# A change to a kernel

A Trainium2 kernel in Tile for eight cores. Each change is traced through the code before it is run; then its result is given, and at the end why.

## The inputs

From the reference program:

~~~python
D_MODEL = 1024
BATCH = 1
SEQ = 512
DEPTH = 1
RET_HEADS = 4
RET_DK = 256
RET_DV = 512
RET_QK = RET_HEADS * RET_DK
RET_V = RET_HEADS * RET_DV
RET_CHUNK = 128
ROPE_BASE = 10000.0
LRU_WIDTH = 1536
LRU_BLOCKS = 8
LRU_BLOCK = LRU_WIDTH // LRU_BLOCKS
CONV_WIDTH = 4
LRU_C = 8.0
N_GROUPS = 4
EXPERTS_PER_GROUP = 8
N_EXPERTS = N_GROUPS * EXPERTS_PER_GROUP
TOP_K = 2
D_EXPERT = 512
MOE_ROWS = 128
IN_WIDTHS = (RET_QK, RET_QK, RET_V, RET_V, LRU_WIDTH, LRU_WIDTH, 2 * D_MODEL)
LN_EPS = 1e-5
DEEPNORM_ALPHA = (2.0 * DEPTH) ** 0.25
DEEPNORM_BETA = (8.0 * DEPTH) ** -0.25
kernel_name = 'hybrid_retention_rglru_hmoe_deepnorm'
~~~

The reference program's inputs, by name, type and shape, before any split over the cores:

~~~text
x: bfloat16 [1, 512, 1024]
w_in: bfloat16 [1, 1024, 11264]
b_merge: bfloat16 [1, 2048]
conv_w: bfloat16 [1, 4, 1536]
conv_b: bfloat16 [1, 1536]
w_rg_r: bfloat16 [1, 8, 192, 192]
b_rg_r: bfloat16 [1, 1536]
w_rg_i: bfloat16 [1, 8, 192, 192]
b_rg_i: bfloat16 [1, 1536]
lru_lambda: bfloat16 [1, 1536]
w_ret_o: bfloat16 [1, 2048, 1024]
w_lru_o: bfloat16 [1, 1536, 1024]
w_out: bfloat16 [1, 1024, 1024]
ln1_g: bfloat16 [1, 1024]
ln1_b: bfloat16 [1, 1024]
w_group: bfloat16 [1, 1024, 4]
b_group: bfloat16 [1, 4]
w_exp_router: bfloat16 [1, 1024, 32]
b_exp_router: bfloat16 [1, 32]
w_e_gate: bfloat16 [1, 32, 1024, 512]
w_e_up: bfloat16 [1, 32, 1024, 512]
w_e_down: bfloat16 [1, 32, 512, 1024]
ln2_g: bfloat16 [1, 1024]
ln2_b: bfloat16 [1, 1024]
~~~

## The kernel

This version passes the check below. Parts that the changes do not touch are left out, as marked.

~~~python
import numpy as np
import ml_dtypes
import concourse.bass as bass
from concourse import mybir
from concourse.libnrt import CoreAddress, logical_to_physical_core_id
from concourse.replica_groups import get_dma_mask_from_physical
A = mybir.AluOpType
AF = mybir.ActivationFunctionType
F32 = mybir.dt.float32
BF = mybir.dt.bfloat16
U32 = mybir.dt.uint32
X = mybir.AxisListType.X
AX = ("core_a", "core_b", "hbm")
GROUPS = [list(range(8))]
ALPHA = 2.0 ** 0.25
EPS = 1e-5
CAP = 64
FIVE = [mybir.EngineType.PE, mybir.EngineType.Activation, mybir.EngineType.DVE, mybir.EngineType.Pool, mybir.EngineType.SP]
GELU = AF.Gelu_apprx_tanh
def input_shard_spec():
    return {
        "w_e_gate": (None, AX, None, None),
# ... lines 23 to 33 left out
    }
def _decay():
    half = 128
    inv = 10000.0 ** (-np.arange(half, dtype=np.float64) / half)
    n = np.arange(512, dtype=np.float64)
    ang = (np.arange(512, dtype=np.float32)[None, :] * inv.astype(np.float32)[:, None]).astype(np.float64)
    cos, sin = np.cos(ang), np.sin(ang)
    lg = [np.log1p(-(2.0 ** (-5.0 - h))) for h in range(4)]
    return n, cos, sin, lg
def _own_queries(b):
    t = np.arange(512)
    return t[(t // 8) % 2 == b]
def _q_tables():
    n, cos, sin, lg = _decay()
    out = np.zeros((8, 128, 2, 256))
    for c in range(8):
        up = np.exp(lg[c // 2] * n)[None, :]
        own = _own_queries(c % 2)
        out[c, :, 0], out[c, :, 1] = (cos * up)[:, own], (sin * up)[:, own]
    return out.astype(ml_dtypes.bfloat16)
def _k_tables():
    n, cos, sin, lg = _decay()
    out = np.zeros((4, 128, 2, 512))
    for h in range(4):
        dn = np.exp(-lg[h] * n)[None, :] / 16.0
        out[h, :, 0], out[h, :, 1] = cos * dn, sin * dn
    return out.astype(ml_dtypes.bfloat16)
def _mask_tables():
    m = np.arange(128)
    out = np.zeros((2, 128, 64))
    for b in range(2):
        out[b] = m[:, None] <= _own_queries(b)[:64][None, :]
    return out.astype(ml_dtypes.bfloat16)
def _consts_bf():
    p = np.arange(128)
    ident = np.eye(128)
# ... lines 70 to 79 left out
    parts = [ident, ustrict, ones, 0.5 * e16, e32b.reshape(128, 64), iota, 0.5 * e32, a_hi * ident, (ALPHA - a_hi) * ident]
    return np.concatenate(parts, axis=1).astype(ml_dtypes.bfloat16)
def _consts_f32():
    p = np.arange(128)
    avg = (p[:, None] % 64 == p[None, :] % 64) * 0.5
    avg4 = (p[:, None] % 32 == p[None, :] % 32) * 0.25
    res = np.zeros((128, 2, 2, 2, 16))
    for h in range(2):
# ... lines 88 to 93 left out
    iota32 = np.broadcast_to(np.arange(32)[None, :], (128, 32))
    return np.concatenate([np.eye(128), avg, avg4, res.reshape(128, 128), iota32, sgn], axis=1).astype(ml_dtypes.bfloat16)
def _consts_rows():
    p = np.arange(128)
    out = np.zeros((4, 256))
    for q in range(4):
        out[q, 0:128] = p // 32 == q
        out[q, 128:256] = p // 64 == q
    return out.astype(ml_dtypes.bfloat16)
def kernel(tc, ins, outs):
    nc = tc.nc
    pe, ve, ac, gp, sy = nc.tensor, nc.vector, nc.scalar, nc.gpsimd, nc.sync
# ... lines 106 to 111 left out
    rw_d = nc.inline_tensor(_consts_rows(), name="consts_rows")
    ei_d = nc.inline_tensor(np.broadcast_to(np.arange(32, dtype=np.float32).reshape(8, 1, 4), (8, 128, 4)).copy(), name="expert_ids")
    pid = sy.partition_id()
    head = pid // 2
# ... lines 116 to 119 left out
    with ExitStack() as st:
        cp = st.enter_context(tc.sbuf_pool(name="const", bufs=1))
        wp = st.enter_context(tc.sbuf_pool(name="wts", bufs=1))
        ps = st.enter_context(tc.psum_pool(name="ps", bufs=8))
        def bank(dt=F32, w=512, name="ps"):
            return ps.tile([128, w], dt, name=name, tag="ps")
        SD = mybir.DependencyInfo(mybir.DependencyClass.Sync, mybir.DependencyReason.DATA)
        ND = mybir.DependencyInfo(mybir.DependencyClass.NoSync, mybir.DependencyReason.DATA)
        def after(inst, ref):
            tc.add_manual_dep(inst.ins, ref.ins.name, SD)
        rows = cp.tile([10, 192], BF, name="rows")
        for i, nm in ((7, "lru_lambda"), (5, "b_rg_r"), (6, "b_rg_i")):
            ac.dma_start(out=rows[i : i + 1, :], in_=ins[nm][:, :])
        gp.dma_start(out=rows[0:4, :], in_=ins["conv_w"][0])
        gp.dma_start(out=rows[4:5, :], in_=ins["conv_b"][:, :])
        gp.dma_start(out=rows[8:10, 0:128], in_=ins["b_merge"][0].rearrange("(a d) -> a d", a=2))
        idt = cp.tile([128, 128], BF, name="idt")
# ... lines 137 to 139 left out
        xs = ap_.tile([128, 4, 1024], BF, name="xs", tag="T8a")
        for k in range(4):
            sy.dma_start(out=xs[:, k, :], in_=x_d[128 * k : 128 * k + 128, :])
        wl = wp.tile([128, 8, 512], BF, name="wl", tag="E5")
        sy.dma_start(out=wl[:, :, 0:256], in_=w_in[:, :, bass.ds(6144 + 192 * pid, 256)])
        sy.dma_start(out=wl[:, :, 256:512], in_=w_in[:, :, bass.ds(7680 + 192 * pid, 256)])
        wqk = wp.tile([128, 2, 8, 256], BF, name="wqk", tag="W0")
        wv = wp.tile([128, 8, 512], BF, name="wv", tag="W1")
        wg = wp.tile([128, 8, 512], BF, name="wg", tag="W2")
        wmt = wp.tile([128, 2, 8, 256], BF, name="wmt", tag="W3")
# ... lines 150 to 156 left out
        wrg = wp.tile([128, 2, 192], BF, name="wrg")
        wrg1 = wp.tile([128, 2, 192], BF, name="wrg1")
        gp.memset(wrg1[64:128], 0.0)
        for a, nm in enumerate(("w_rg_r", "w_rg_i")):
            sy.dma_start(out=wrg[:, a, :], in_=ins[nm][0, 0, 0:128, :])
            sy.dma_start(out=wrg1[0:64, a, :], in_=ins[nm][0, 0, 128:192, :])
        sy.dma_start(out=kt, in_=kt_d[bass.ds(head, 1), :, :, :].rearrange("o p a n -> p (o a) n"))
        sy.dma_start(out=qt, in_=qt_d[bass.ds(pid, 1), :, :, :].rearrange("o p a n -> p (o a) n"))
# ... lines 165 to 168 left out
        wlo = wp.tile([128, 1024], BF, name="wlo")
        wlo1 = wp.tile([128, 1024], BF, name="wlo1")
# ... lines 171 to 173 left out
        cbt = cp.tile([128, 688], BF, name="cbt")
# ... lines 175 to 182 left out
        wro = wp.tile([128, 4, 1024], BF, name="wro")
        sy.dma_start(out=wro[:], in_=ins["w_ret_o"][0].rearrange("(h t p) n -> h p t n", h=4, p=128)[bass.ds(head, 1)].rearrange("o p t n -> p (o t) n"))
        xo = cp.tile([128, 512], BF, name="xo")
# ... lines 186 to 189 left out
        wo_ = [wp.tile([128, 4, 1024], BF, name=f"wo{i}", tag=f"W{4 + i}") for i in range(2)]
        cf = cp.tile([128, 128 * 4 + 35], F32, name="cf")
        cfb = ap_.tile([128, 128 * 4 + 35], BF, name="cfb", tag="tg")
# ... lines 193 to 195 left out
        lnp = cp.tile([128, 2, 512], BF, name="lnp")
        lnq = cp.tile([128, 2, 256], BF, name="lnq")
        for i in range(2):
            sy.dma_start(out=wo_[i][:], in_=ins["w_out"][0, 512 * i : 512 * i + 512].rearrange("(c p) n -> p c n", p=128))
        identf = cf[:, 0:128]
        avg = cf[:, 128:256]
        avg4 = cf[:, 256:384]
        rsel = cf[:, 384:512].rearrange("p (h u m) -> p h u m", h=2, u=2)
        iota32 = cf[:, 512:544]
        sgn = cf[:, 544:547]
        wrt = cp.tile([128, 8, 36], BF, name="wrt")
        gp.dma_start(out=wrt[:, :, 0:4], in_=ins["w_group"][0].rearrange("(c p) n -> p c n", p=128))
        gp.dma_start(out=wrt[:, :, 4:36], in_=ins["w_exp_router"][0].rearrange("(c p) n -> p c n", p=128))
        rbias = cp.tile([64, 36], BF, name="rbias")
        gp.dma_start(out=rbias[:, 0:4], in_=ins["b_group"][0, :].partition_broadcast(64))
        gp.dma_start(out=rbias[:, 4:36], in_=ins["b_exp_router"][0, :].partition_broadcast(64))
        gbr = cp.tile([16, 128], BF, name="gbr")
        for a, nm in enumerate(("ln1_g", "ln1_b")):
            gp.dma_start(out=gbr[8 * a : 8 * a + 8, :], in_=ins[nm][0].rearrange("(c p) -> c p", p=128))
        eid = cp.tile([128, 4], F32, name="eid")
        sy.dma_start(out=eid[:], in_=ei_d[bass.ds(pid, 1), :, :].rearrange("o p e -> p (o e)"))
# ... lines 217 to 219 left out
        def load_expert(i, ref=None):
            nm, e = order[i]
            w_ = wp.tile([128, 8, 512] if nm != "d" else [128, 4, 1024], BF, name=f"e{nm}{e}", tag=f"E{i}" if i < 6 else f"W{i - 6}")
            d_ = sy.dma_start(out=w_[:], in_=ins[srcs[nm]][0, e].rearrange("(c p) n -> p c n", p=128))
            if len(wdma) >= 2:
                after(d_, wdma[-2])
            if ref is not None:
                after(d_, ref)
            wdma.append(d_)
            wexp[nm, e] = w_
        for i in range(3):
            load_expert(i)
        ioe = cp.tile([128, 64, 16], BF, name="ioe")
        gp.tensor_copy(out=ioe[:], in_=iota.unsqueeze(2).to_broadcast([128, 64, 16]))
        wz = cp.tile([128, 512], BF, name="wz")
        ve.memset(wz[:], 0.0)
        def warm(n, behind=None):
            p_ = bank()
            for i in range(n):
                m_ = pe.matmul(p_[:], lhsT=wz[:, 0:128], rhs=wz[:], start=True, stop=True)
                if behind is not None:
                    tc.add_manual_dep(m_.ins, behind.ins.name, ND)
            return m_
        wtab = cp.tile([128, 2], F32, name="wtab")
        ac.preload_act_table_set("natural_log_exp_and_others")
        warm(7)
        xT = ap_.tile([128, 8, 512], BF, name="xT", tag="T8b")
        for k in range(4):
# ... lines 248 to 251 left out
            if k != 1:
                ve.tensor_copy(out=xT[:, :, 128 * k : 128 * k + 128], in_=src)
            else:
                ac.copy(out=xT[:, :, 128 * k : 128 * k + 128], in_=src)
        par = cp.tile([128, 2, 12], F32, name="par")
        ve.memset(par[:, 1, :], 0.5)
# ... lines 258 to 260 left out
        ve.tensor_copy(out=par[:, 0, 0:10], in_=pp0[:, 0:10])
        ve.tensor_copy(out=par[0:64, 1, 0:8], in_=pp0[0:64, 16:24])
        hb = cp.tile([128, 2, 5], F32, name="hb")
        ve.tensor_scalar(out=hb[:], in0=par[:, :, 5:10], scalar1=0.5, scalar2=None, op0=A.mult)
        lam = par[:, :, 7]
        spt = cp.tile([128, 2, 8], F32, name="spt")
        ab_, ee, w1p, lnw, wm1, rc, y0, cc = (spt[:, :, i] for i in range(8))
        ac.activation(out=ab_, in_=lam, func=AF.Abs)
        ac.activation(out=ee, in_=ab_, func=AF.Exp, scale=-1.0)
        ve.tensor_scalar(out=w1p, in0=ee, scalar1=1.0, scalar2=None, op0=A.add)
        ac.activation(out=lnw, in_=w1p, func=AF.Ln)
        ve.tensor_scalar(out=wm1, in0=w1p, scalar1=1.0, scalar2=1e-30, op0=A.subtract, op1=A.max)
        ve.reciprocal(out=rc, in_=wm1)
        ve.tensor_tensor(out=y0, in0=lnw, in1=ee, op=A.mult)
        ve.tensor_tensor(out=y0, in0=y0, in1=rc, op=A.mult)
        ve.tensor_scalar(out=wm1, in0=lam, scalar1=-1.0, scalar2=0.0, op0=A.mult, op1=A.max)
        ve.tensor_tensor(out=y0, in0=y0, in1=wm1, op=A.add)
        cpos = cp.tile([128, 2], F32, name="cpos")
        cneg = cp.tile([128, 2], F32, name="cneg")
        ve.tensor_scalar(out=cpos[:], in0=y0, scalar1=4.0, scalar2=None, op0=A.mult)
        ve.tensor_scalar(out=cneg[:], in0=y0, scalar1=-4.0, scalar2=None, op0=A.mult)
        lp = []
        for t in range(3):
            p_ = bank()
            for c in range(8):
                st_, sp_ = c == 0, c == 7
                if t == 1:
                    pe.matmul(p_[0:64, :], lhsT=wl[:, c, 128:192], rhs=xT[:, c, :], start=st_, stop=sp_)
                    pe.matmul(p_[64:128, :], lhsT=wl[:, c, 384:448], rhs=xT[:, c, :], start=st_, stop=sp_)
                else:
                    pe.matmul(p_[:], lhsT=wl[:, c, 128 * t : 128 * t + 128], rhs=xT[:, c, :], start=st_, stop=sp_)
            lp.append(p_)
        PT = (128, 64)
        u_ps = (lp[0][:, :], lp[1][0:64, :])
# ... lines 295 to 297 left out
        for t in range(2):
            P = PT[t]
            acc = ap_.tile([P, 512], F32, name=f"uc{t}")
# ... lines 301 to 306 left out
            b_ = ap_.tile([128, 512], BF, name=f"ucb{t}")
            if t == 1:
                gp.memset(b_[64:128], 0.0)
            ac.copy(out=b_[0:P], in_=acc[:])
            uc.append(acc), ucb.append(b_)
        for t in range(2):
            if t == 0:
                gt = ap_.tile([128, 4, 512], F32, name="gt", tag="T8d")
            ac.activation(out=gt[0 : PT[t], t, :], in_=g_ps[t], func=GELU)
            gl.append(gt[0 : PT[t], t, :])
        xTq = ap_.tile([128, 8, 256], BF, name="xTq", tag="xTq")
        for c in range(8):
# ... lines 319 to 322 left out
        gs = ap_.tile([128, 8, 2, 4, 16], BF, name="gs", tag="gs")
# ... lines 324 to 332 left out
        gr = ap_.tile([128, 8, 128], BF, name="gr")
# ... lines 334 to 340 left out
        def rope(w_, rhs, N, tab, nm):
            raw = ap_.tile([128, 2, N], BF, name=f"{nm}raw", tag="rt" if nm == "k" else "qraw")
            p2 = [bank(), bank()] if N == 512 else [bank()] * 2
            for t in range(2):
                o_ = p2[t][:, 0:N] if N == 512 else p2[t][:, N * t : N * t + N]
                for c in range(8):
                    pe.matmul(o_, lhsT=w_[:, c, 128 * t : 128 * t + 128], rhs=rhs[:, c, :], start=c == 0, stop=c == 7)
                if N == 512:
                    ac.copy(out=raw[:, t, :], in_=o_)
            if N != 512:
                ac.copy(out=raw[:], in_=p2[0][:].rearrange("p (t n) -> p t n", t=2))
            rot = ap_.tile([128, 2, N], BF, name=f"{nm}rot")
            t1 = ap_.tile([128, 4, N], BF, name=f"{nm}tmp", tag="tmp")
# ... lines 354 to 357 left out
            ve.tensor_tensor(out=rot[:, 1, :], in0=t1[:, 2, :], in1=t1[:, 1, :], op=A.add)
            return rot
        kr = rope(wk, xT, 512, kt, "k")
        tha = ap_.tile([128, 4, 512], F32, name="tha", tag="T8a")
        th = [[tha[0 : PT[t], 2 * t + a, :] for a in range(2)] for t in range(2)]
        for t in range(2):
            P = PT[t]
            for a in range(2):
                p_ = bank()
                sl = slice(0, 128) if t == 0 else slice(128, 192)
                pe.matmul(p_[0:P, :], lhsT=wrg[:, a, sl], rhs=ucb[0][:], start=True, stop=False)
                pe.matmul(p_[0:P, :], lhsT=wrg1[:, a, sl], rhs=ucb[1][:], start=False, stop=True)
                ac.activation(out=th[t][a], in_=p_[0:P, :], func=AF.Tanh, scale=0.5, bias=hb[0:P, t, a : a + 1])
        av, tv = [], []
        for t in range(2):
            P = PT[t]
            t_ = gt[0:P, 2 + t, :]
            ac.activation(out=t_, in_=th[t][0], func=AF.Tanh, scale=cpos[0:P, t : t + 1], bias=cpos[0:P, t : t + 1])
            tv.append(t_)
        for t in range(2):
            P = PT[t]
            a_ = ap_.tile([P, 512], F32, name=f"a{t}")
            ac.activation(out=a_[:], in_=th[t][0], func=AF.Exp, scale=cneg[0:P, t : t + 1], bias=cneg[0:P, t : t + 1])
            av.append(a_)
        for t in range(2):
            P = PT[t]
# ... lines 384 to 394 left out
            l_ = ap_.tile([128, 512], BF, name=f"lru{t}")
            if t == 1:
                gp.memset(l_[64:128], 0.0)
            ve.tensor_tensor(out=l_[0:P], in0=hs, in1=gl[t], op=A.mult)
            lru.append(l_)
        qr = rope(wq, xTq, 256, qt, "q")
        vs = ap_.tile([128, 4], F32, name="vs")
        vn = ap_.tile([128, 4], F32, name="vn")
        vc = ap_.tile([128, 4, 512], BF, name="vc")
        vr = ap_.tile([128, 4, 512], F32, name="vr", tag="T8c")
# ... lines 405 to 411 left out
        sg = ap_.tile([128, 4, 256], BF, name="sg")
        tg = ap_.tile([128, 4, 256], BF, name="tg", tag="tg")
        for u in range(2):
# ... lines 415 to 425 left out
            )
        def to_owner(recv_t, send_t, pat, stream=None, **sizes):
            with tc.collective(replica_groups=GROUPS, shared_outs=[recv_t], sems=1, stream=stream) as cc_:
                (recv,) = cc_.sems
                inc = cc_.remote_dma_broadcast_einops(recv_t, send_t, remote_sem=recv, rearrange=pat, sizes=sizes or None)
                cc_.wait_inc(recv, inc, acquire=[recv_t])
        sT = ap_.tile([128, 4, 256], BF, name="sT")
        for m in range(4):
            p_ = bank()
            N = 256 - 64 * m
# ... lines 436 to 438 left out
            if N > 64:
                ac.copy(out=sT[:, m, 64 * m + 64 : 256], in_=p_[:, 64:N])
        ls = ap_.tile([128, 4096], BF, name="ls", tag="T8d")
        lr = ap_.tile([128, 4096], BF, name="lr", tag="T8a")
        for k in range(4):
            for hh in range(2):
                p_ = bank()
                pe.matmul(p_[:], lhsT=lru[0][:, 128 * k : 128 * k + 128], rhs=wlo[:, 512 * hh : 512 * hh + 512], start=True, stop=False)
                pe.matmul(p_[:], lhsT=lru[1][:, 128 * k : 128 * k + 128], rhs=wlo1[:, 512 * hh : 512 * hh + 512], start=False, stop=True)
                o_ = ls[:, 1024 * k + 512 * hh : 1024 * k + 512 * hh + 512]
                if hh == 0:
                    ac.copy(out=o_, in_=p_[:])
                else:
                    ls_op = ve.tensor_copy(out=o_, in_=p_[:])
        load_expert(3, ls_op)
        to_owner(lr[:], ls[:], "R (S j) f -> S (R j) f")
        lnr = ap_.tile([4, 1792], BF, name="lnr", tag="tmp")
# ... lines 456 to 458 left out
        ac.dma_start(out=lrow, in_=rw_d[:, :])
        for a, nm in enumerate(("g", "b")):
            ac.dma_start(out=ln1r[:, a, :], in_=ins[f"ln1_{nm}"][0].rearrange("(h f) -> h f", h=2))
            ac.dma_start(out=ln2r[:, a, :], in_=ins[f"ln2_{nm}"][0].rearrange("(q f) -> q f", q=4))
        gbp = bank(BF, 1024)
        pe.transpose(gbp[:, 0:16], gbr[:], ident[0:16, 0:16])
        gbt = cp.tile([128, 2, 8], F32, name="gbt")
        gbb = cp.tile([128, 16], BF, name="gbb")
        ve.tensor_copy(out=gbb[:], in_=gbp[:, 0:16])
        ve.tensor_copy(out=gbt[:], in_=gbp[:, 0:16].rearrange("p (a c) -> p a c", a=2))
        wrg2 = cp.tile([128, 1, 8, 36], F32, name="wrg2")
        for a in range(1):
            gp.tensor_tensor(out=wrg2[:, a], in0=wrt[:], in1=gbt[:, a, :].unsqueeze(2).to_broadcast([128, 8, 36]), op=A.mult)
        rt = ap_.tile([128, 4, 256], BF, name="rt", tag="rt")
        sq = ap_.tile([128, 4, 256], BF, name="sq", tag="tg")
# ... lines 474 to 489 left out
        rs = ap_.tile([128, 2], F32, name="rs")
        mh = cp.tile([128, 8], F32, name="mh")
        ve.memset(mh[:], -0.5)
        ve.memset(mh[:, 4:8], 2.718281828459045)
        ve.tensor_scalar(out=rs[:], in0=pq[:, 0:2], scalar1=4.0 / 512.0, scalar2=4.0 * EPS, op0=A.mult, op1=A.add)
        rstd = ap_.tile([128, 2], F32, name="rstd")
        gp.tensor_tensor(out=rstd[:], in0=rs[:], in1=mh[:, 0:2], op=A.pow)
        rsd = ap_.tile([128, 2048], BF, name="rsd", tag="T8c")
        rr = ap_.tile([128, 2048], BF, name="rr", tag="T8b")
        for i in range(2):
            for hh in range(2):
                p_ = bank()
                for t in range(4):
                    pe.matmul(
                        p_[:], lhsT=rt[:, t, 128 * i : 128 * i + 128], rhs=wro[:, t, 512 * hh : 512 * hh + 512],
                        start=t == 0, stop=t == 3,
                    )
                o_ = rsd[:, 1024 * i + 512 * hh : 1024 * i + 512 * hh + 512]
                if hh == 0:
                    ac.activation(out=o_, in_=p_[:], func=AF.Copy, scale=rstd[:, i : i + 1])
                else:
                    rs_op = ve.tensor_scalar(out=o_, in0=p_[:], scalar1=rstd[:, i : i + 1], scalar2=None, op0=A.mult)
        for i in range(4, 7):
            load_expert(i, rs_op)
        rr_op = to_owner(rr[:], rsd[:], "R (k S j) f -> S (R k j) f", k=2, j=8)
        pcs = bank()
        for a in range(2):
            for c in range(8):
                pe.matmul(
                    pcs[0:64, 36 * a : 36 * a + 36], lhsT=gbb[:, 8 * a + c : 8 * a + c + 1].to_broadcast([128, 64]),
                    rhs=wrt[:, c, :], start=c == 0, stop=c == 7,
                )
        ncs = cp.tile([64, 36], F32, name="ncs")
        cst = cp.tile([64, 36], F32, name="cst")
        ncs_op = ve.tensor_scalar(out=ncs[:], in0=pcs[0:64, 0:36], scalar1=-1.0, scalar2=None, op0=A.mult)
        tc.add_manual_dep(ncs_op.ins, rs_op.ins.name, ND)
        ve.tensor_tensor(out=cst[:], in0=pcs[0:64, 36:72], in1=rbias[:], op=A.add)
        for a in range(2):
            p_ = bank()
            pe.matmul(p_[:], lhsT=lrow[0:2, 128:256], rhs=ln1r[:, a, :], start=True, stop=True)
            ac.copy(out=lnp[:, a, :], in_=p_[:])
        p_ = bank()
        for a in range(2):
            pe.matmul(p_[:, 256 * a : 256 * a + 256], lhsT=lrow[0:4, 0:128], rhs=ln2r[:, a, :], start=True, stop=True)
        ac.copy(out=lnq[:], in_=p_[:].rearrange("p (a f) -> p a f", a=2))
        warm(2)
        pL = bank()
        for c in range(8):
            for k in range(4):
                pe.matmul(
                    pL[:, 64 * c + 16 * k : 64 * c + 16 * k + 16], lhsT=lr[:, 1024 * k + 128 * c : 1024 * k + 128 * c + 128],
                    rhs=e16, start=True, stop=True,
                )
        m1 = ap_.tile([128, 8, 64], F32, name="m1", tag="a0")
        ve.scalar_tensor_tensor(
            out=m1[:], in0=grv[:, 1], scalar=1.0, in1=pL[:].rearrange("p (c t) -> p c t", c=8), op0=A.add, op1=A.mult
        )
        warm(4)
        mT = ap_.tile([128, 8, 64], BF, name="mT", tag="qraw")
        m2 = ap_.tile([128, 8, 64], F32, name="m2", tag="a1")
        for q in range(2):
            pR = bank()
            cs = slice(4 * q, 4 * q + 4)
            for c in range(4 * q, 4 * q + 4):
                for i in range(2):
                    pe.matmul(
                        pR[:, 64 * (c % 4) + 32 * i : 64 * (c % 4) + 32 * i + 32],
                        lhsT=rr[:, 1024 * i + 128 * c : 1024 * i + 128 * c + 128], rhs=e32, start=True, stop=True,
                    )
            m2_op = ve.scalar_tensor_tensor(
                out=m2[:, cs], in0=grv[:, 0, cs], scalar=1.0, in1=pR[:, 0:256].rearrange("p (c t) -> p c t", c=4),
                op0=A.add, op1=A.mult,
            )
            ve.tensor_tensor(out=mT[:, cs], in0=m1[:, cs], in1=m2[:, cs], op=A.add)
        epsc = cp.tile([128, 9], F32, name="epsc")
        ve.memset(epsc[:], 0.0)
        ve.memset(epsc[:, 1:2], EPS)
        def group_stats(zs, ng, mat, nm, behind=()):
            w_ = 3 if ng == 2 else 9
            p_ = bank()
            pe.matmul(p_[:, 0:w_], lhsT=mat, rhs=epsc[:, 0:w_], start=True, stop=False)
            s6 = cp.tile([128, 6 * len(zs)], F32, name=f"s6{nm}")
            mv = cp.tile([128, 10], F32, name=f"mv{nm}")
            if ng == 4:
                ve.memset(mv[:, 5:6], 1.0)
            for i, z in enumerate(zs):
                b_ = ve.bn_stats(out=s6[:, 6 * i : 6 * i + 6], in_=z)
                for ref in behind:
                    tc.add_manual_dep(b_.ins, ref.ins.name, ND)
            ve.bn_aggr(out=mv[:, 0:2], in_=s6[:])
            q_ = cp.tile([128, 12], F32, name=f"q_{nm}")
            if ng == 2:
                ve.tensor_tensor(out=mv[:, 2:3], in0=mv[:, 0:1], in1=sgn[:, 0:1], op=A.mult)
                pe.matmul(p_[:, 0:w_], lhsT=mat, rhs=mv[:, 0:w_], start=False, stop=True)
                ve.tensor_copy(out=q_[:, 0:w_], in_=p_[:, 0:w_])
                v_ = ve.scalar_tensor_tensor(out=q_[:, 10:11], in0=q_[:, 2:3], scalar=q_[:, 2:3], in1=q_[:, 1:2], op0=A.mult, op1=A.add)
            else:
                ve.tensor_tensor(
                    out=mv[:, 2:10].rearrange("p (a b) -> p a b", a=2)[:, :, 0:3], in0=mv[:, 0:1].unsqueeze(2).to_broadcast([128, 2, 3]),
                    in1=sgn.unsqueeze(1).to_broadcast([128, 2, 3]), op=A.mult,
                )
                pe.matmul(p_[:, 0:w_], lhsT=mat, rhs=mv[:, 0:w_], start=False, stop=True)
                ve.tensor_copy(out=q_[:, 0:w_], in_=p_[:, 0:w_])
                v_ = ve.scalar_tensor_tensor(
                    out=q_[:, 1:5], in0=q_[:, 1:5], scalar=1.0, in1=q_[:, 5:9], op0=A.mult, op1=A.mult, accum_out=q_[:, 10:11]
                )
            gp.tensor_tensor(out=q_[:, 11:12], in0=q_[:, 10:11], in1=mh[:, 0:1], op=A.pow)
            return q_[:, 0:1], q_[:, 11:12], v_
        xp = ap_.tile([128, 512], F32, name="xp", tag="uc1")
        pos_ = [bank(), bank()]
        for a in range(2):
            cs = slice(256 * a, 256 * a + 256)
            po = pos_[a][:, 0:256]
            for i in range(2):
                pe.matmul(po, lhsT=aI[i], rhs=xo[:, cs], start=i == 0, stop=False)
            for c in range(8):
                for h in range(2):
                    po_op = pe.matmul(
                        po[64 * h : 64 * h + 64, :], lhsT=mT[:, c, :],
                        rhs=wo_[c // 4][:, c % 4, 512 * h + 256 * a : 512 * h + 256 * a + 256], start=False, stop=c == 7,
                    )
            ac.copy(out=xp[:, cs], in_=po)
        warm(2, po_op)
        mu, rsd1, _ = group_stats([p_[:, 0:256] for p_ in pos_], 2, avg, "a")
        pt = bank()
        for c in range(4):
            pe.transpose(pt[:, 128 * c : 128 * c + 128], xp[:, 128 * c : 128 * c + 128], identf)
        xpT = ap_.tile([128, 4, 128], F32, name="xpT", tag="a0")
        ac.copy(out=xpT[:], in_=pt[:].rearrange("p (c t) -> p c t", c=4))
        pl = bank()
        for c in range(8):
            lg_op = pe.matmul(
                pl[0:64, 0:36], lhsT=xpT[:, c % 4, 64 * (c // 4) : 64 * (c // 4) + 64], rhs=wrg2[:, 0, c, :],
                start=c == 0, stop=c == 7,
            )
        x1 = ap_.tile([128, 512], F32, name="x1", tag="gs")
        ve.scalar_tensor_tensor(out=x1[:], in0=xp[:], scalar=mu, in1=lnp[:, 0, :], op0=A.subtract, op1=A.mult)
        x1h = ap_.tile([128, 512], BF, name="x1h", tag="ucb1")
        for f in range(1):
            fs = slice(256 * f, 256 * f + 256)
            xh_op = ve.scalar_tensor_tensor(out=x1h[:, fs], in0=x1[:, fs], scalar=rsd1, in1=lnp[:, 1, fs], op0=A.mult, op1=A.add)
        xall = ap_.tile([128, 2, 8, 256], BF, name="xall", tag="T8c")
        with tc.collective(replica_groups=GROUPS, shared_outs=[xall[:, 0]], sems=1, stream="x0") as cc_:
# ... lines 633 to 637 left out
        rb = ap_.tile([64, 36], F32, name="rb")
        rb_op = ve.scalar_tensor_tensor(out=rb[:], in0=ncs[:], scalar=mu[0:64, :], in1=pl[0:64, 0:36], op0=A.mult, op1=A.add)
        tc.add_manual_dep(rb_op.ins, xh_op.ins.name, ND)
        fs = slice(256, 512)
        ve.scalar_tensor_tensor(out=x1h[:, fs], in0=x1[:, fs], scalar=rsd1, in1=lnp[:, 1, fs], op0=A.mult, op1=A.add)
        lg = ap_.tile([64, 8 + 32], F32, name="lg")
        ve.memset(lg[:, 4:8], -3e38)
        ve.scalar_tensor_tensor(out=lg[:, 0:4], in0=rb[:, 0:4], scalar=rsd1[0:64, :], in1=cst[:, 0:4], op0=A.mult, op1=A.add)
        ve.scalar_tensor_tensor(out=lg[:, 8:40], in0=rb[:, 4:36], scalar=rsd1[0:64, :], in1=cst[:, 4:36], op0=A.mult, op1=A.add)
        g8 = ap_.tile([64, 8], F32, name="g8")
        gi = ap_.tile([64, 8], U32, name="gi")
        ve.max(out=g8[:], in_=lg[:, 0:8])
        gex = ap_.tile([64, 4], F32, name="gex")
        gd = ap_.tile([64, 4], F32, name="gd")
        gd_op = ve.tensor_scalar(out=gd[:], in0=lg[:, 0:4], scalar1=g8[:, 0:1], scalar2=None, op0=A.subtract)
        gex_op = gp.tensor_tensor(out=gex[:], in0=mh[0:64, 4:8], in1=gd[:], op=A.pow)
        ve.max_index(out=gi[:], in_max=g8[:], in_values=lg[:, 0:8])
        sm = ap_.tile([64, 16], F32, name="sm")
        ve.tensor_copy(out=sm[:, 0:1], in_=gi[:, 0:1])
        pen = ap_.tile([64, 4], F32, name="pen")
        ve.tensor_scalar(out=pen[:], in0=iota32[0:64, 0:4], scalar1=sm[:, 0:1], scalar2=-1e30, op0=A.not_equal, op1=A.mult)
        em = ap_.tile([64, 32], F32, name="em")
# ... lines 660 to 663 left out
        e8 = ap_.tile([64, 8], F32, name="e8")
        ei = ap_.tile([64, 8], U32, name="ei")
        ve.max(out=e8[:], in_=em[:])
        ve.max_index(out=ei[:], in_max=e8[:], in_values=em[:])
        def to_all(recv_t, send_t, pat, stream, **sizes):
            with tc.collective(replica_groups=GROUPS, shared_outs=[recv_t], sems=1, stream=stream) as cc_:
                (recv,) = cc_.sems
                inc = cc_.remote_dma_broadcast_einops(recv_t, send_t, remote_sem=recv, repeat=pat, sizes=sizes)
                cc_.wait_inc(recv, inc, acquire=[recv_t])
        to_all(xall[:, 1], x1h[:, 256:512], "R (q j) f -> S (R j) q f", "x1", j=16)
        ti = ap_.tile([64, 4], F32, name="ti")
        ix = ap_.tile([128, 4, 4], F32, name="ix")
        ti_op = ve.tensor_copy(out=ti[:, 0:2], in_=ei[:, 0:2])
        red_op = ve.tensor_reduce(out=sm[:, 2:3], in_=gex[:], op=A.add, axis=X)
        tc.add_manual_dep(red_op.ins, ti_op.ins.name, ND)
        ve.tensor_tensor(out=sm[:, 6:7], in0=e8[:, 0:1], in1=e8[:, 1:2], op=A.subtract)
        ac.activation(out=sm[:, 7:8], in_=sm[:, 6:7], func=AF.Tanh, scale=0.5)
        ve.reciprocal(out=sm[:, 8:9], in_=sm[:, 2:3])
        ve.tensor_scalar(out=sm[:, 9:10], in0=sm[:, 8:9], scalar1=0.5, scalar2=None, op0=A.mult)
        ve.scalar_tensor_tensor(out=ti[:, 2:3], in0=sm[:, 7:8], scalar=1.0, in1=sm[:, 9:10], op0=A.add, op1=A.mult)
        tw_op = ve.tensor_tensor(out=ti[:, 3:4], in0=sm[:, 8:9], in1=ti[:, 2:3], op=A.subtract)
        to_all(ix[:], ti[:], "R (k j) i -> S (R j) k i", "b", j=16)
        mk = ap_.tile([128, 16], BF, name="mk")
        mt = ap_.tile([128, 8, 4], BF, name="mt")
        ixv = ix[:, :, 0:2].unsqueeze(3).to_broadcast([128, 4, 2, 4])
        ve.tensor_tensor(out=mt[:].rearrange("p (k i) e -> p k i e", i=2), in0=ixv, in1=eid[:].unsqueeze(1).unsqueeze(1).to_broadcast([128, 4, 2, 4]), op=A.is_equal)
        mtv = mt[:].rearrange("p (k i) e -> p i k e", i=2)
        mk_op = ve.tensor_tensor(out=mk[:].rearrange("p (k e) -> p k e", k=4), in0=mtv[:, 0], in1=mtv[:, 1], op=A.add)
        warm(19, lg_op)
        pc = bank()
        pe.matmul(pc[:, 0:16], lhsT=ustrict, rhs=mk[:], start=True, stop=False)
        for k in range(3):
            pe.matmul(
                pc[:, 4 * k + 4 : 16].rearrange("p (a e) -> p a e", e=4), lhsT=ones,
                rhs=mk[:, 4 * k : 4 * k + 4].unsqueeze(1).to_broadcast([128, 3 - k, 4]), start=False, stop=k == 2,
            )
        off = ap_.tile([128, 16], F32, name="off")
        ve.tensor_scalar(out=off[:], in0=mk[:], scalar1=-4096.0, scalar2=4096.0, op0=A.mult, op1=A.add)
        pos = ap_.tile([128, 16], BF, name="pos")
        ve.tensor_tensor(out=pos[:], in0=off[:], in1=pc[:, 0:16], op=A.add)
        sel = ap_.tile([128, 64, 16], BF, name="sel", tag="qrot")
        for a in range(2):
            ks = slice(8 * a, 8 * a + 8)
            sel_op = ve.tensor_tensor(out=sel[:, :, ks], in0=ioe[:, :, ks], in1=pos[:, ks].unsqueeze(1).to_broadcast([128, 64, 8]), op=A.is_equal)
        posf = cp.tile([128, 4, 4], F32, name="posf")
        pf_op = ve.tensor_tensor(out=posf[:].rearrange("p k e -> p (k e)"), in0=off[:], in1=pc[:, 0:16], op=A.add)
        tc.add_manual_dep(pf_op.ins, sel_op.ins.name, ND)
# ... lines 711 to 713 left out
        cnt = cp.tile([128, 9], F32, name="cnt")
        cnu = cp.tile([128, 1], U32, name="cnu")
        ve.tensor_reduce(out=cnt[:, 0:1], in_=pn[:, 0:4], op=A.max, axis=X)
        ve.tensor_scalar(out=cnt[:, 1:8], in0=iota32[:, 1:8], scalar1=float(CAP), scalar2=cnt[:, 0:1], op0=A.mult, op1=A.is_lt)
        ve.tensor_reduce(out=cnt[:, 8:9], in_=cnt[:, 1:8], op=A.add, axis=X)
        ve.tensor_copy(out=cnu[:], in_=cnt[:, 8:9])
        wm_ = ap_.tile([128, 8, 4], BF, name="wm_")
        web = ap_.tile([128, 16], BF, name="web")
        ve.tensor_tensor(
            out=wm_[:].rearrange("p (k i) e -> p k i e", i=2), in0=mt[:].rearrange("p (k i) e -> p k i e", i=2),
            in1=ix[:, :, 2:4].unsqueeze(3).to_broadcast([128, 4, 2, 4]), op=A.mult,
        )
        wmv = wm_[:].rearrange("p (k i) e -> p i k e", i=2)
        ve.tensor_tensor(out=web[:].rearrange("p (k e) -> p k e", k=4), in0=wmv[:, 0], in1=wmv[:, 1], op=A.add)
        selw = ap_.tile([128, 16, 64], BF, name="selw", tag="krot")
        ve.tensor_tensor(out=selw[:].rearrange("p a s -> p s a"), in0=sel[:], in1=web[:].unsqueeze(1).to_broadcast([128, 64, 16]), op=A.mult)
        for i in range(7, 12):
            load_expert(i, tw_op)
        xr_op = gp.tensor_tensor(out=x1[:], in0=x1[:], in1=rsd1.to_broadcast([128, 512]), op=A.mult)
        tc.add_manual_dep(xr_op.ins, sel_op.ins.name, SD)
        gp.tensor_tensor(out=x1[:], in0=x1[:], in1=lnp[:, 1, :], op=A.add)
        xg = ap_.tile([128, 8, 256], BF, name="xg", tag="tmp")
        for i in range(4):
            p_ = bank()
            for b in range(2):
                c = (0, 4, 2, 6)[i] + b
                for k in range(4):
                    pe.matmul(
                        p_[:, 256 * b : 256 * b + 256],
# ... lines 743 to 746 left out
            if i % 2 == 0:
                ve.tensor_copy(out=xg[:, (0, 4, 2, 6)[i] : (0, 4, 2, 6)[i] + 2, :].rearrange("p b (e s) -> p b e s", e=4), in_=p_[:].rearrange("p (b s e) -> p b e s", b=2, e=4))
            else:
                ac.copy(out=xg[:, (0, 4, 2, 6)[i] : (0, 4, 2, 6)[i] + 2, :].rearrange("p b (e s) -> p b e s", e=4), in_=p_[:].rearrange("p (b s e) -> p b e s", b=2, e=4))
        selT = ap_.tile([128, 2, 512], BF, name="selT", tag="sT")
        p_ = bank(BF, 1024)
        swv = selw[:].rearrange("p (k e) s -> p k (e s)", k=4)
        for pr in range(2):
            for k in range(4):
                pe.transpose(p_[:, 512 * pr + 128 * k : 512 * pr + 128 * k + 128], swv[:, k, 128 * pr : 128 * pr + 128], ident)
        ac.copy(out=selT[:], in_=p_[:].rearrange("p (a n) -> p a n", a=2))
        more = nc.values_load(cnu[0:1, 0:1], engines=FIVE, min_val=0, max_val=512 // CAP - 1)
        yb = ap_.tile([128, 2, 1024], BF, name="yb", tag="vc")
        hT = []
        for e in range(4):
            pgu = bank()
            for a, w_ in enumerate((wexp["g", e], wexp["u", e])):
                for f in range(4):
                    o_ = pgu[:, 256 * a + 64 * f : 256 * a + 64 * f + 64]
                    for c in range(8):
                        pe.matmul(
                            o_, lhsT=w_[:, c, 128 * f : 128 * f + 128], rhs=xg[:, c, 64 * e : 64 * e + 64],
                            start=c == 0, stop=c == 7,
                        )
            sl = ap_.tile([128, 256], F32, name="sl", bufs=2)
            ac.activation(out=sl[:], in_=pgu[:, 0:256], func=AF.Silu)
            h_ = ap_.tile([128, 256], BF, name="hT", bufs=4)
            ve.tensor_tensor(out=h_[:], in0=sl[:], in1=pgu[:, 256:512], op=A.mult)
            hT.append(h_)
        def down(pr):
            for hh in range(2):
                py = bank()
# ... lines 779 to 784 left out
                if hh == 0:
                    ac.copy(out=yb[:, pr, 0:512], in_=py[:])
                else:
                    ve.tensor_copy(out=yb[:, pr, 512:1024], in_=py[:])
        def combine(u, pr, banks):
            for i in range(4):
                k, hh = 2 * u + i // 2, i % 2
                pe.matmul(
                    banks[i][:], lhsT=selT[:, pr, 128 * k : 128 * k + 128], rhs=yb[:, pr, 512 * hh : 512 * hh + 512],
                    start=pr == 0, stop=pr == 1,
                )
        yrs, yss = [], []
        down(0)
        pcb = [bank() for _ in range(4)]
        combine(0, 0, pcb)
        down(1)
        for u in range(2):
            ys = ap_.tile([128, 2048], BF, name=f"ys{u}", tag=("T8a", "T8d")[u])
            yr = ap_.tile([128, 2048], BF, name=f"yr{u}", tag=("yr1", "xTq")[u])
            if u == 1:
                pcb = [bank() for _ in range(4)]
                combine(1, 0, pcb)
            combine(u, 1, pcb)
            for i in range(4):
                o_ = ys[:, 512 * i : 512 * i + 512]
                if i == 3 and u == 1:
                    ac.copy(out=o_[:, 0:256], in_=pcb[i][:, 0:256])
                    ve.tensor_copy(out=o_[:, 256:512], in_=pcb[i][:, 256:512])
                elif i % 2 == 0:
                    ac.copy(out=o_, in_=pcb[i][:])
                else:
                    ve.tensor_copy(out=o_, in_=pcb[i][:])
            yss.append(ys)
            yrs.append(yr)
        with tc.If(more > 0):
            with tc.For_i(0, more):
                ve.tensor_scalar(out=posf[:], in0=posf[:], scalar1=float(CAP), scalar2=None, op0=A.subtract)
                with tc.For_i(0, 4) as e_:
                    wgt = [wexp["g", 0], wexp["u", 0], wexp["d", 0]]
                    for w_, nm in zip(wgt, ("w_e_gate", "w_e_up", "w_e_down")):
                        sy.dma_start(out=w_[:], in_=ins[nm][0, bass.ds(e_, 1)].rearrange("o (c p) n -> p (o c) n", p=128))
                    pos_e = ap_.tile([128, 4], BF, name="pos_e")
                    web_e = ap_.tile([128, 4], F32, name="web_e")
                    ve.tensor_copy(out=pos_e[:], in_=posf[:, :, bass.ds(e_, 1)].rearrange("p k o -> p (k o)"))
                    ve.tensor_copy(out=web_e[:], in_=web[:].rearrange("p (k e) -> p k e", k=4)[:, :, bass.ds(e_, 1)].rearrange("p k o -> p (k o)"))
                    sel_e = sel[:, 0:16, :].rearrange("p s a -> p (s a)").rearrange("p (k s) -> p k s", k=4)
                    selw_e = selw[:, 0:4, :]
# ... lines 832 to 850 left out
                    h_ = ap_.tile([128, 4, 64], BF, name="h_e", tag="hT", bufs=4)
                    with tc.For_i(0, 4) as f_:
# ... lines 853 to 859 left out
                        sl = ap_.tile([128, 64], F32, name="sl_e", tag="sl", bufs=2)
# ... lines 861 to 872 left out
                    for u in range(2):
                        for i in range(4):
                            k, hh = 2 * u + i // 2, i % 2
                            p_ = bank()
                            pe.matmul(
                                p_[:], lhsT=selT[0:64, 0, 128 * k : 128 * k + 128], rhs=yb[0:64, 0, 512 * hh : 512 * hh + 512],
                                start=True, stop=True,
                            )
                            o_ = yss[u][:, 512 * i : 512 * i + 512]
                            ve.tensor_tensor(out=o_, in0=o_, in1=p_[:], op=A.add)
        for u in range(2):
            to_owner(yrs[u][:], yss[u][:], "R (S j) f -> S (R j) f", stream=f"y{u}")
        oall = ap_.tile([128, 4, 1024], BF, name="oall", tag="T8b")
        gp.memset(oall[:], 0.0)
        ov = out[0].rearrange("(k t) d -> k t d", k=4)
        prev = ()
        for u in range(2):
            pz = bank()
            for q in range(4):
                pe.matmul(
                    pz[32 * q : 32 * q + 32, 0:256], lhsT=rsel[:, q // 2, u, :], rhs=x1[:, 256 * (q % 2) : 256 * (q % 2) + 256],
                    start=True, stop=False,
                )
            for k in range(2):
                for q in range(4):
                    pe.matmul(
                        pz[32 * q : 32 * q + 32, 0:256], lhsT=e32b[:, k, :],
                        rhs=yrs[u][:, 1024 * k + 256 * q : 1024 * k + 256 * q + 256], start=False, stop=k == 1,
                    )
            mu2, rsd2, v_op = group_stats([pz[:, 0:256]], 4, avg4, f"b{u}", prev)
            o1 = ap_.tile([128, 256], F32, name=f"o1{u}", tag=f"uc{u}")
            ob = ap_.tile([128, 256], BF, name=f"ob{u}", tag=f"ucb{u}")
            o1_op = ve.scalar_tensor_tensor(out=o1[:], in0=pz[:, 0:256], scalar=mu2, in1=lnq[:, 0, :], op0=A.subtract, op1=A.mult)
            tc.add_manual_dep(o1_op.ins, v_op.ins.name, ND)
            ob_op = ve.scalar_tensor_tensor(out=ob[:], in0=o1[:], scalar=rsd2, in1=lnq[:, 1, :], op0=A.mult, op1=A.add)
            prev = (o1_op,)
            mine = oall[:, 2 * u : 2 * u + 2]
            with tc.collective(replica_groups=GROUPS, shared_outs=[mine], sems=2, stream=f"o{u}") as cc_:
                for arm in tc.SwitchCoreId([mybir.EngineType.Pool], n=128):
                    me = arm.logical % 8
                    p_root = logical_to_physical_core_id(arm.logical - me, arm.node_id_4)
                    p_me = logical_to_physical_core_id(arm.logical, arm.node_id_4)
# ... lines 915 to 928 left out
                    if me == 0:
                        total = 0
                        for o_ in range(8):
                            p_o = logical_to_physical_core_id(arm.logical + o_, arm.node_id_4)
                            total += bin(get_dma_mask_from_physical(p_o, p_root)).count("1")
                        for k in range(2):
                            cc_.wait_inc(cc_.sems[k], total, acquire=[oall[:, 2 * u + k]])
            for k in range(2):
                (sy if k == 0 else ac).dma_start(out=ov[2 * u + k], in_=oall[:, 2 * u + k, :])
~~~

## The check

Each version is built for the chip and then run in the instruction-level simulator with its race detector on. The run must end, and the outputs must be finite and agree with the reference within bounds. A version can fail by a data race, a semaphore race, a deadlock, NaN or inf, wrong values, a read of memory that it has not written, or a refusal by the build. The simulator fills memory that was never written with NaN and refuses most reads of bytes that still belong to an earlier tile. Tile gives a tile its slot at its first write; tiles of one tag take their slots in the order in which the code first writes them, while other ready work may be reordered; a deadlock over slots is found when the kernel is built.

## Change 1, to the kernel above

~~~diff
--- before.py
+++ after.py
@@ -509,7 +509,7 @@
                     ac.activation(out=o_, in_=p_[:], func=AF.Copy, scale=rstd[:, i : i + 1])
                 else:
                     rs_op = ve.tensor_scalar(out=o_, in0=p_[:], scalar1=rstd[:, i : i + 1], scalar2=None, op0=A.mult)
-        for i in range(4, 7):
+        for i in range(4, 6):
             load_expert(i, rs_op)
         rr_op = to_owner(rr[:], rsd[:], "R (k S j) f -> S (R k j) f", k=2, j=8)
         pcs = bank()
@@ -564,10 +564,13 @@
         epsc = cp.tile([128, 9], F32, name="epsc")
         ve.memset(epsc[:], 0.0)
         ve.memset(epsc[:, 1:2], EPS)
-        def group_stats(zs, ng, mat, nm, behind=()):
+        def stat_bank(ng, mat):
             w_ = 3 if ng == 2 else 9
             p_ = bank()
             pe.matmul(p_[:, 0:w_], lhsT=mat, rhs=epsc[:, 0:w_], start=True, stop=False)
+            return p_
+        def group_stats(zs, ng, p_, mat, nm, behind=()):
+            w_ = 3 if ng == 2 else 9
             s6 = cp.tile([128, 6 * len(zs)], F32, name=f"s6{nm}")
             mv = cp.tile([128, 10], F32, name=f"mv{nm}")
             if ng == 4:
@@ -580,7 +583,7 @@
             q_ = cp.tile([128, 12], F32, name=f"q_{nm}")
             if ng == 2:
                 ve.tensor_tensor(out=mv[:, 2:3], in0=mv[:, 0:1], in1=sgn[:, 0:1], op=A.mult)
-                pe.matmul(p_[:, 0:w_], lhsT=mat, rhs=mv[:, 0:w_], start=False, stop=True)
+                mm_ = pe.matmul(p_[:, 0:w_], lhsT=mat, rhs=mv[:, 0:w_], start=False, stop=True)
                 ve.tensor_copy(out=q_[:, 0:w_], in_=p_[:, 0:w_])
                 v_ = ve.scalar_tensor_tensor(out=q_[:, 10:11], in0=q_[:, 2:3], scalar=q_[:, 2:3], in1=q_[:, 1:2], op0=A.mult, op1=A.add)
             else:
@@ -588,29 +591,29 @@
                     out=mv[:, 2:10].rearrange("p (a b) -> p a b", a=2)[:, :, 0:3], in0=mv[:, 0:1].unsqueeze(2).to_broadcast([128, 2, 3]),
                     in1=sgn.unsqueeze(1).to_broadcast([128, 2, 3]), op=A.mult,
                 )
-                pe.matmul(p_[:, 0:w_], lhsT=mat, rhs=mv[:, 0:w_], start=False, stop=True)
+                mm_ = pe.matmul(p_[:, 0:w_], lhsT=mat, rhs=mv[:, 0:w_], start=False, stop=True)
                 ve.tensor_copy(out=q_[:, 0:w_], in_=p_[:, 0:w_])
                 v_ = ve.scalar_tensor_tensor(
                     out=q_[:, 1:5], in0=q_[:, 1:5], scalar=1.0, in1=q_[:, 5:9], op0=A.mult, op1=A.mult, accum_out=q_[:, 10:11]
                 )
             gp.tensor_tensor(out=q_[:, 11:12], in0=q_[:, 10:11], in1=mh[:, 0:1], op=A.pow)
-            return q_[:, 0:1], q_[:, 11:12], v_
+            return q_[:, 0:1], q_[:, 11:12], (v_, mm_)
         xp = ap_.tile([128, 512], F32, name="xp", tag="uc1")
         pos_ = [bank(), bank()]
         for a in range(2):
-            cs = slice(256 * a, 256 * a + 256)
-            po = pos_[a][:, 0:256]
+            cs = slice(384 * a, 384 + 128 * a)
+            po = pos_[a][:, 0 : 384 - 256 * a]
             for i in range(2):
                 pe.matmul(po, lhsT=aI[i], rhs=xo[:, cs], start=i == 0, stop=False)
             for c in range(8):
                 for h in range(2):
                     po_op = pe.matmul(
                         po[64 * h : 64 * h + 64, :], lhsT=mT[:, c, :],
-                        rhs=wo_[c // 4][:, c % 4, 512 * h + 256 * a : 512 * h + 256 * a + 256], start=False, stop=c == 7,
+                        rhs=wo_[c // 4][:, c % 4, 512 * h + 384 * a : 512 * h + 384 + 128 * a], start=False, stop=c == 7,
                     )
             ac.copy(out=xp[:, cs], in_=po)
         warm(2, po_op)
-        mu, rsd1, _ = group_stats([p_[:, 0:256] for p_ in pos_], 2, avg, "a")
+        mu, rsd1, _ = group_stats([pos_[0][:, 0:384], pos_[1][:, 0:128]], 2, stat_bank(2, avg), avg, "a")
         pt = bank()
         for c in range(4):
             pe.transpose(pt[:, 128 * c : 128 * c + 128], xp[:, 128 * c : 128 * c + 128], identf)
@@ -727,7 +730,7 @@
         ve.tensor_tensor(out=web[:].rearrange("p (k e) -> p k e", k=4), in0=wmv[:, 0], in1=wmv[:, 1], op=A.add)
         selw = ap_.tile([128, 16, 64], BF, name="selw", tag="krot")
         ve.tensor_tensor(out=selw[:].rearrange("p a s -> p s a"), in0=sel[:], in1=web[:].unsqueeze(1).to_broadcast([128, 64, 16]), op=A.mult)
-        for i in range(7, 12):
+        for i in range(6, 12):
             load_expert(i, tw_op)
         xr_op = gp.tensor_tensor(out=x1[:], in0=x1[:], in1=rsd1.to_broadcast([128, 512]), op=A.mult)
         tc.add_manual_dep(xr_op.ins, sel_op.ins.name, SD)
@@ -807,10 +810,7 @@
             combine(u, 1, pcb)
             for i in range(4):
                 o_ = ys[:, 512 * i : 512 * i + 512]
-                if i == 3 and u == 1:
-                    ac.copy(out=o_[:, 0:256], in_=pcb[i][:, 0:256])
-                    ve.tensor_copy(out=o_[:, 256:512], in_=pcb[i][:, 256:512])
-                elif i % 2 == 0:
+                if i % 2 == 0:
                     ac.copy(out=o_, in_=pcb[i][:])
                 else:
                     ve.tensor_copy(out=o_, in_=pcb[i][:])
@@ -885,7 +885,8 @@
         oall = ap_.tile([128, 4, 1024], BF, name="oall", tag="T8b")
         gp.memset(oall[:], 0.0)
         ov = out[0].rearrange("(k t) d -> k t d", k=4)
-        prev = ()
+        pzs, sb = [], []
+        warm(4)
         for u in range(2):
             pz = bank()
             for q in range(4):
@@ -893,13 +894,20 @@
                     pz[32 * q : 32 * q + 32, 0:256], lhsT=rsel[:, q // 2, u, :], rhs=x1[:, 256 * (q % 2) : 256 * (q % 2) + 256],
                     start=True, stop=False,
                 )
+            pzs.append(pz)
+            sb.append(stat_bank(4, avg4))
+        prev = ()
+        for u in range(2):
+            pz = pzs[u]
             for k in range(2):
                 for q in range(4):
-                    pe.matmul(
+                    fd_ = pe.matmul(
                         pz[32 * q : 32 * q + 32, 0:256], lhsT=e32b[:, k, :],
                         rhs=yrs[u][:, 1024 * k + 256 * q : 1024 * k + 256 * q + 256], start=False, stop=k == 1,
                     )
-            mu2, rsd2, v_op = group_stats([pz[:, 0:256]], 4, avg4, f"b{u}", prev)
+                    if u == 1:
+                        tc.add_manual_dep(fd_.ins, mm_op.ins.name, ND)
+            mu2, rsd2, (v_op, mm_op) = group_stats([pz[:, 0:256]], 4, sb[u], avg4, f"b{u}", prev)
             o1 = ap_.tile([128, 256], F32, name=f"o1{u}", tag=f"uc{u}")
             ob = ap_.tile([128, 256], BF, name=f"ob{u}", tag=f"ucb{u}")
             o1_op = ve.scalar_tensor_tensor(out=o1[:], in0=pz[:, 0:256], scalar=mu2, in1=lnq[:, 0, :], op0=A.subtract, op1=A.mult)
~~~

### Trace

**Step 1. The hunks, in order.**
- `range(4, 7)` becomes `range(4, 6)`: expert load 6 (tag `W0`) leaves the block gated by `rs_op`.
- `stat_bank` is split out of `group_stats`: one "ps" bank and the `epsc` matmul.
- `group_stats` takes `p_` as its third argument and returns `(v_, mm_)`.
- The output projection is cut 384/128 instead of 256/256; `pos_`, `xp`, `xo` and `wo_` indices change.
- The first statistics call gets two unequal chunks and a new bank.
- `range(7, 12)` becomes `range(6, 12)`: load 6 is now gated by `tw_op`.
- The last `ys` piece is copied whole by Vector instead of half by Scalar and half by Vector.
- The tail gains `warm(4)` and opens both `pz` banks and both statistics banks before the `yrs` matmuls; a NoSync edge orders the u=1 matmuls after `mm_op`.

**Step 2. Is load 6 lost, doubled or out of order?** The calls are now i = 0..2, 3, 4..5, 6..11, so each of the twelve runs once. For i=6, `tag=f"E{i}" if i < 6 else f"W{i - 6}"` gives `W0`, the slot of `wqk`. The first writes of tag `W0` remain `wqk`, then load 6. `wdma[-2]` at that call is load 4, as it was. The experts read `wexp[...]` well below, after all twelve calls, so the name exists.

Can the later gate close a cycle? `tw_op` depends on `ti` and `sm`, which come from logits and `wrg2`; none of that chain reads an expert weight. Loads 7 to 11 follow load 6 on the same SP queue under the same gate. The load reaches its reader later, which costs time only.

**Step 3. Arguments and names.** The definition is `(zs, ng, p_, mat, nm, behind=())`. The first call passes list, 2, `stat_bank(2, avg)`, `avg`, "a"; the tail passes list, 4, `sb[u]`, `avg4`, name, `prev`. Both line up. The return is unpacked as `mu, rsd1, _` and `mu2, rsd2, (v_op, mm_op)`. Both branches set `mm_`. `mm_op` is read only under `if u == 1`, after trip u=0 has bound it.

**Step 4. The 384/128 cut.**
- a=0: `cs` = 0:384, `po` = columns 0:384, `rhs` columns 512h to 512h+384.
- a=1: `cs` = 384:512, `po` = 0:128, `rhs` columns 512h+384 to 512h+512.

The widths agree in every matmul. For h=1, a=1 the range is 896:1024, the end of `wo_`'s 1024 columns. Together the copies write `xp` columns 0:512 with no gap, so the four transposes and `x1` read written bytes. 384 fp32 are 1536 bytes, inside a 2 KiB bank, and each `po` has its own bank.

Accumulation: the `i == 0` matmul has `start=True` over all 128 partitions and the full new width, so the bits are set wherever the two 64-partition halves later add. The Trainium skill's page on PSUM says a matmul without the first flag adds where the bit is set; this holds for columns 0:384 and for 0:128.

**Step 5. Do unequal chunks spoil the mean?** `bn_stats` writes six values per chunk to `s6[:, 0:6]` and `s6[:, 6:12]`; `bn_aggr` reads all twelve. Equal weighting would bias the mean toward the 128-column chunk. Six words per chunk leave room for two (count, mean, spread) triples, in which case aggregation is weighted 384 to 128. The Trainium skill does not say how `bn_aggr` weights its parts, and no printed line settles it; nothing printed shows equal weighting either. This remains the main numerical uncertainty. Each chunk is one PSUM input of at most 512 columns, and the other operand is SBUF, so VectorE reads a single PSUM tensor.

**Step 6. The statistics bank of the first call.** The list is only slices; `stat_bank` then allocates after `warm(2, po_op)`, the same place in bank order as formerly. Its first matmul writes 3 columns with `start=True`; `mm_` adds to the same 3 with `start=False`. `epsc` is memset over all nine columns before that.

**Step 7. The `ys` copy.** For u=1, i=3, `i % 2` is 1, so Vector writes `ys` columns 1536:2048 entirely from `pcb[3]`. All four pieces are still written before `to_owner`. Two engines no longer touch that bank, which removes a serialisation and no needed wait: the remaining copy carries its own dependencies.

**Step 8. Bank count in the tail.** The new order of first writes is warm, pz0, sb0, pz1, sb1: five tiles against `bufs=8`. The warm tile has no reader and frees after its four matmuls. The preceding `pcb` and loop banks are released by copies that need nothing from the tail. After sb1 no `bank()` is called, so pz0, sb0, pz1 and sb1 can stay held without anyone waiting for a slot.

**Step 9. Do the open groups disturb each other?** pz0, sb0, pz1 and sb1 are all open together. Each `bank()` is 512 fp32, one whole bank, and the first flag clears bits only in its own bank's written quadrants. Within pz, q = 0..3 start at partitions 0, 32, 64, 96: four separate quadrants, each started once. The later `e32b` matmuls add to the same quadrants and columns 0:256. In sb, the start writes columns 0:9 on all partitions and `mm_` adds nine columns of `mv`; `mv[:, 5:6]` is memset, columns 2:5 and 6:9 come from the product with `sgn`, and 0:2 come from `bn_aggr`. Every read word is written.

**Step 10. Early operands.** The hoisted pz matmuls read `x1`, `rsel` and `lnp`-derived content. `x1`'s final write is `gp.tensor_tensor(... op=A.add)`, traced far above, so the tracked read-after-write orders both trips. `epsc` and `avg4` are older still. `yrs[u]` is read only in the second loop, after `cc_.wait_inc(recv, inc, acquire=[recv_t])`.

**Step 11. Can the new edges cycle?** u=1's `fd_` waits in queue order for u=0's `mm_op`, both on TensorE, so a NoSync edge is meaningful. `mm_op` needs VectorE work on pz0, which needs only `yrs[0]`. u=1's `bn_stats` follows `o1_op` of u=0 through `prev`. Nothing in u=0 needs u=1; the chain is forward only. VectorE reading pz0 while TensorE writes pz1 touches different banks.

**Step 12. Weighing.** No printed line yields a race, an unwritten read, a slot cycle or an illegal operand. The riskiest new access is the pair of statistics banks held open beside both pz banks, closed by one bank per `bank()` tile and five tiles against eight slots. The remaining doubt is the weighting in `bn_aggr`, which would show as wrong values. The forecast is that the version passes.

Verdict before the run: it passes the check (chance of passing: 85 in 100).

### Result

The version passed the check.

## Why change 1 passed

A near version deadlocked:

~~~text
concourse.bass_interp.DeadlockException: Deadlock detected!
Tile ps_1459 (needed by I-1424, BassTileConditionalBlock from kernel.py::829) is waiting for a slot of tag 'ps' (without tag= or offset=, a tile's tag is its name) of pool 'ps' (bufs=8); only 4 of that tag's slots are held (by ps_1410, ps_1415, ps_1417, ps_1422), but this control-flow block can't start until as many are free as its body uses.
If the tiles on a line above must be live at the same time, raise bufs= for their tag or give some of them another tag.
[cut]
~~~

From that version to this one:

~~~diff
--- before.py
+++ after.py
@@ -817,14 +817,4 @@
             yss.append(ys)
             yrs.append(yr)
-        pzs, sb = [], []
-        for u in range(2):
-            pz = bank()
-            for q in range(4):
-                pe.matmul(
-                    pz[32 * q : 32 * q + 32, 0:256], lhsT=rsel[:, q // 2, u, :], rhs=x1[:, 256 * (q % 2) : 256 * (q % 2) + 256],
-                    start=True, stop=False,
-                )
-            pzs.append(pz)
-            sb.append(stat_bank(4, avg4))
         with tc.If(more > 0):
             with tc.For_i(0, more):
@@ -896,6 +886,16 @@
         gp.memset(oall[:], 0.0)
         ov = out[0].rearrange("(k t) d -> k t d", k=4)
+        pzs, sb = [], []
+        warm(4)
+        for u in range(2):
+            pz = bank()
+            for q in range(4):
+                pe.matmul(
+                    pz[32 * q : 32 * q + 32, 0:256], lhsT=rsel[:, q // 2, u, :], rhs=x1[:, 256 * (q % 2) : 256 * (q % 2) + 256],
+                    start=True, stop=False,
+                )
+            pzs.append(pz)
+            sb.append(stat_bank(4, avg4))
         prev = ()
-        warm(4)
         for u in range(2):
             pz = pzs[u]
~~~

The change opens four long-lived PSUM tiles early: `pzs.append(pz)` and `sb.append(stat_bank(4, avg4))` for both `u`. The weakest point is where these stand relative to `with tc.If(more > 0):`. The near version opened them before that block and the build found a deadlock: four of the eight `ps` slots were held by `ps_1410, ps_1415, ps_1417, ps_1422`, the two `pz` and two `sb` tiles. The steps of 5, 2, 5 and 2 from `ps_1410` to I-1424 fit a bank with four matmuls and then a bank with one, twice over.

The rule comes from the message: a control-flow block cannot start until as many slots are free as its body uses. The body calls `p_ = bank()` eight times in the printed `u`/`i` loop, and only four of the eight slots were free. The four tiles cannot be freed first. Each `pz` closes only with matmuls on `yrs[u]`, and each `sb` only with the matmul on `mv`, computed from that `pz`. Those follow `to_owner(yrs[u][:], yss[u][:], ...)`, which sends the `yss` that the block updates.

Here the loop stands after `gp.memset(oall[:], 0.0)`, behind the block and both `to_owner` calls, so the block's slots are not contested by these tiles. Afterwards `warm(4)` and the four tiles make five against `bufs=8`, and no printed later line calls `bank()`. The near version yields no program, and this pass shows nothing about a chip.

The trace in hindsight. The forecast was right. Step 8 decided it: it counted "five tiles against `bufs=8`" and noted that no later `bank()` is called. Both hold on recount over the printed lines. 

What Step 8 did not test is the rule that the near version met: the slots that `tc.If` needs before it can start, and hence that the loop must stand after it. Its count alone would not separate the two versions.

Step 5 left the weighting in `bn_aggr` for 384 and 128 columns open; the pass settles that the result lies within the check's bounds. Step 8 rested on left-out lines inside the tail's collective, where a `bank()` call was not excluded.

To carry over. When PSUM tiles are opened earlier and stay live, check whether a Tile control-flow block that does not use them lies between their first write and their last use: the block needs the slots of their tag that its body newly takes free before it starts, and deadlocks if those tiles leave too few and can only be released by work that follows it.
